# A change to a kernel

A Trainium2 kernel in raw Bass. Each change is traced through the code before it is run; then its result is given, and at the end why.

## The inputs

From the reference program:

~~~python
D_MODEL = 1024
BATCH = 1
SEQ = 512
DEPTH = 1
MIX_WIDTH = D_MODEL
POOL_WIDTH = D_MODEL // 4
POOL_WINDOWS = (2, 4, 8, 16)
POOL_GROUP = POOL_WIDTH // len(POOL_WINDOWS)
HEAD_DIM = 64
ATTN_WIDTH = MIX_WIDTH - POOL_WIDTH
N_HEADS = ATTN_WIDTH // HEAD_DIM
DILATED_CONFIGS = ((128, 1), (512, 4), (2048, 16))
BLOCK = 128
ROPE_THETA = 10000.0
IN_WIDTH = POOL_WIDTH + 3 * ATTN_WIDTH
_FF_RAW = -(-8 * D_MODEL // 3)
D_FF = ((_FF_RAW + 255) // 256) * 256
EPS = 1e-6
DEPTH_2 = 2
CHUNK = 64
N_MIXERS = 2
RET_HEADS = 4
RET_QK_DIM = 256
RET_V_DIM = 512
RET_IN = 2 * RET_HEADS * RET_QK_DIM + 2 * RET_HEADS * RET_V_DIM
SB_HEADS = 16
SB_HEAD_DIM = D_MODEL // SB_HEADS
SB_QBLOCK = 128
FFN_HIDDEN = -(-(8 * D_MODEL) // (3 * 256)) * 256
N_RET = (DEPTH_2 + 1) // 2
N_SB = DEPTH_2 // 2
_drawn_inputs = setup_inputs
def setup_inputs(seed=0):
    out = dict(first_inputs(seed))
    for name, value in second_inputs(seed + 1).items():
        if name != "x":
            out[name + "_2"] = value
    return out
def setup_inputs(seed=0):
    import zlib
    import numpy as np
    out = dict(_drawn_inputs(seed))
    spreads = {}
    factors = {'mix_norm_2': 3.348,
     'ffn_norm_2': 4.622,
     'ret_out_norm_2': 7.667,
     'sb_q_norm_2': 99.496,
     'sb_k_norm_2': 99.315}
    for name, (base, spread) in spreads.items():
        noise = np.random.default_rng([zlib.crc32(name.encode()), seed]).standard_normal(out[name].shape)
        drawn = base * np.exp(spread * noise) if base else spread * noise
        out[name] = __import__('jax').numpy.asarray(drawn.astype(out[name].dtype))
    for name, factor in factors.items():
        out[name] = (out[name] * factor).astype(out[name].dtype)
    return out
~~~

## The kernel

This version passes the check below. Parts that the changes do not touch are left out, as marked.

~~~python
from contextlib import ExitStack
import numpy as np
import concourse.bass as bass
from concourse import mybir
P = 128
T = 512
D = 1024
DC = D // P
FF = 2816
FC = FF // P
HALF = FC // 2
POOL_TILES = 2
PAIRS1 = 6
RET_H, RET_QT, RET_VT = 4, 2, 4
PAIRS3 = 8
TB = T // P
# ... lines 17 to 27 left out
U_RET = U_DOWN1 + 2 * DC
# ... lines 29 to 39 left out
G_MIX1, G_POST1, G_FFN1, G_POSTF1, G_MIX2, G_FFN2, G_MIX3, G_FFN3 = (DC * n for n in range(8))
# ... lines 41 to 53 left out
class Unit:
    def __init__(self, first, i=0, step=0):
        assert step % 2 == 0
        self.s = first % 2
        self.m = i * (step // 2) + first // 2 if step else first // 2
        self.first = first
    def __add__(self, n):
        u = Unit(self.first + n)
        u.m = self.m + ((self.first + n) // 2 - self.first // 2)
        return u
    @property
    def index(self):
        return self.m * 2 + self.s
class Steps:
    def __init__(self, eng, sem):
        self.eng, self.sem, self.base, self.n, self.start = eng, sem, 0, 0, 0
    def at(self, index, per, but=0):
        self.n = 0
        self.base = index * per + (self.start - but)
    def end(self, count=None):
        self.start += self.n if count is None else count
        self.base, self.n = self.start, 0
# ... lines 76 to 78 left out
    def wait(self, back=0):
        self.eng.wait_ge(self.sem, self.base + self.n - back)
def build(nc, ins, out_t):
    ctx = ExitStack()
    with ctx:
# ... lines 84 to 89 left out
        def scratch(tensors):
            with ExitStack() as stack:
                return [alloc(stack, *t) for t in tensors]
        X = sb("X", [P, DC, T])
        HH = sb("HH", [P, DC, T], F32R)
        HL = sb("HL", [P, DC, T], F32R)
        RAW = [sb(f"RAW{s}", [P, HALF, P]) for s in range(2)]
        WH = [sb(f"WH{s}", [P, HALF, P], F32R) for s in range(2)]
        WL = [sb(f"WL{s}", [P, HALF, P], F32R) for s in range(2)]
        RB = sb("RB", [P, T])
        ACC = sb("ACC", [P, T])
        SQ = scratch([(f"SQ{s}", [P, T]) for s in range(2)])
        ACCH, ACCL = scratch([("ACCH", [P, T], F32R), ("ACCL", [P, T], F32R)])
        sb("SQ_SPACE", [P, 2 * T])
        GAINS = sb("GAINS", [P, G_COLS])
        RBT = sb("RBT", [P, TB])
        IDENT = sb("IDENT", [P, P])
        MEAN = sb("MEAN", [P, P])
        MEANR = sb("MEANR", [P, P], F32R)
        sb("PHASE", [P, 32])
        MH, ML, G1, SG, U1, HD, F = scratch([
            ("MH", [P, FC, T], F32R), ("ML", [P, FC, T], F32R), ("G1", [P, T]), ("SG", [P, T]),
# ... lines 112 to 117 stand in the diff
            return x[:, 5:8, :].rearrange("p c (k n) -> p (c k) n", n=P)[:, 0:chunks, :]
        OWN = {U_FFN1: (RAW3[:], WH3[:], WL3[:]),
               U_OUT1 + 7: (RAW5[:], tiles_as_weights(HH, DC), tiles_as_weights(HL, DC)),
               U_DOWN1 + 15: (RAW6[:], tiles_as_weights(HH, HALF), tiles_as_weights(HL, HALF))}
        OWN_FREE = {U_FFN1: U_OUT1 + 2, U_OUT1 + 7: U_OUT1, U_DOWN1 + 15: U_DOWN1}
        BACK = {U_FFN1 + 1: 4, U_FFN1 + 2: 4, U_RET + 1: 4}
# ... lines 124 to 129 stand in the diff
        pad = 16
        (M1H, M1L, QT1, KT1, VN1, QC, RT, PR, PT, BIAS, CS1, SN1, V1, MX, NM, DEN, RD,
         UP, WA, WB, INV, DF, YT, WPOOL) = scratch([
             ("M1H", [P, DC, T], F32R), ("M1L", [P, DC, T], F32R), ("QT1", [P, 2, T]), ("KT1", [P, 2, T]),
             ("VN1", [P, 2, TB, P]), ("QC", [P, 2, T]), ("RT", [P, 2, T]), ("PR", [P, 2, WIDE]),
             ("PT", [P, 2, WIDE]), ("BIAS", [P, T]), ("CS1", [P, T]), ("SN1", [P, T]),
             ("V1", [P, T]), ("MX", [P, 2, TB]), ("NM", [P, 2, TB]), ("DEN", [P, 2, TB]), ("RD", [P, 2, TB]),
             ("UP", [P, POOL_TILES, pad + T]), ("WA", [P, pad + T]), ("WB", [P, pad + T]),
             ("INV", [P, POOL_TILES, T]), ("DF", [P, POOL_TILES, T]), ("YT", [P, T]), ("WPOOL", [P, POOL_TILES, P])])
        M2H, M2L, CS2, SN2, DECAY, QT2, KT2, SC2, VT2, O2, SG2, TA, TC = scratch([
            ("M2H", [P, RET_H * RET_VT, T], F32R), ("M2L", [P, RET_H * RET_VT, T], F32R), ("CS2", [P, T]),
            ("SN2", [P, T]), ("DECAY", [P, T]), ("QT2", [P, RET_QT, T]), ("KT2", [P, RET_QT, T]), ("SC2", [P, WIDE]),
            ("VT2", [P, TB, T]), ("O2", [P, RET_VT, T]), ("SG2", [P, RET_VT, T]), ("TA", [P, T]), ("TC", [P, T])])
# ... lines 143 to 151 left out
        _, WL4, _, RAW4, _, WH4, _ = scratch([
# ... lines 153 to 166 left out
        B = [ctx.enter_context(nc.psum_tensor(f"B{n}", [P, T], F32)) for n in range(8)]
        s_raw = [sem(f"raw_landed{s}") for s in range(2)]
        s_hi = sem("weights_hi")
        s_lo = sem("weights_lo")
        s_hi_used = sem("weights_hi_used")
        s_unit = sem("unit_done")
# ... lines 173 to 189 left out
        s_h = sem("input_ready")
# ... lines 191 to 211 left out
        def gain(base, c):
            return GAINS[:, bass.ds(c + base, 1)]
        def wait_unit(eng, u):
            eng.wait_ge(s_unit, u.index + 1)
        def split_hi(act, u, chunks):
            if not chunks:
                return
            raw, wh, _ = place(u, chunks)
            act.wait_ge(s_raw[u.s], u.m * 16 + 16)
            if isinstance(u.m, int) and u.index in OWN:
# ... lines 222 to 227 stand in the diff
                start_unit(pe, u, bank, chunks, xh, xl, before, k0, start)
                finish_unit(pe, u, bank, chunks, xh, xl, before, k0, stop)
                return
            high_part(pe, u, bank, chunks, xh, xl, k0, start)
            low_part(pe, u, bank, chunks, xh, k0, stop)
        def high_part(pe, u, bank, chunks, xh, xl, k0=0, start=True, halfway=None):
            wh = WH[u.s]
            pe.wait_ge(s_hi, u.index + 1)
            for c in range(chunks):
                if halfway is not None and c == chunks // 2:
                    halfway()
                pe.matmul(bank, wh[:, c, :], xh[:, k0 + c, :], start=(start and c == 0), stop=False)
                mm = pe.matmul(bank, wh[:, c, :], xl[:, k0 + c, :], start=False, stop=False)
            mm.then_inc(s_hi_used, 1)
        def low_part(pe, u, bank, chunks, xh, k0=0, stop=True):
            wl = WL[u.s]
            pe.wait_ge(s_lo, u.index + 1)
            for c in range(chunks):
                mm = pe.matmul(bank, wl[:, c, :], xh[:, k0 + c, :], start=False,
                               stop=(stop and c == chunks - 1))
            mm.then_inc(s_unit, 1)
        def start_unit(pe, u, bank, chunks, xh, xl, before, k0=0, start=True):
            wh, wl, lag = WH[u.s], WL[u.s], 2
            pe.wait_ge(s_hi, u.index + 1)
            for c in range(chunks - 1 + lag):
# ... lines 253 to 256 left out
                if c == lag:
                    pe.wait_ge(s_lo, u.index + 1)
                if c >= lag:
                    pe.matmul(bank, wl[:, c - lag, :], xh[:, k0 + c - lag, :], start=False, stop=False)
        def some_chunks(pe, u, bank, which, xh, xl, before, weights=None):
            wh, wl = weights or (WH[u.s], WL[u.s])
            if 0 in which:
                pe.wait_ge(s_hi, u.index + 1)
                pe.wait_ge(s_lo, u.index + 1)
# ... lines 266 to 270 left out
        def finish_unit(pe, u, bank, chunks, xh, xl, before, k0=0, stop=True, weights=None):
# ... lines 272 to 274 left out
            pe.matmul(bank, wh[:, c, :], xl[:, k0 + c, :], start=False, stop=False).then_inc(s_hi_used, 1)
            pe.matmul(bank, wl[:, c, :], xh[:, k0 + c, :], start=False, stop=stop).then_inc(s_unit, 1)
# ... lines 277 to 318 left out
        r_acc = sem("r_squares_added")
        r_sum_hi = sem("r_sum_hi")
        r_sum_lo = sem("r_sum_lo")
        r_mean = sem("r_mean_ready")
# ... lines 323 to 361 left out
        def _(sp):
            def load_unit(u, source, chunks):
                if isinstance(u.m, int) and (u.index in OWN or u.index in BACK):
                    sp.wait_ge(s_raw[u.s], u.m * 16)
                if not (isinstance(u.m, int) and (u.index < 2 or u.index in OWN)):
                    sp.wait_ge(s_lo, u.index + 1 - back(u))
                sp.dma_start(place(u, chunks)[0], source).then_inc(s_raw[u.s], 16)
            at = {False: 0, True: 0}
            first = 0
            for count, chunks, large in STRETCHES:
                stream = ins["w_large" if large else "w_small"].rearrange("u p (c n) -> u p c n", c=chunks)
                start = 0
                if first == 0:
                    sp.dma_start(GAINS[:], ins["gains"]).then_inc(s_gains, 16)
                    load_unit(Unit(0), stream[0], chunks)
                    sp.wait_ge(s_x_in[2], 16)
                    load_unit(Unit(1), stream[1], chunks)
                    load_unit(Unit(2), stream[2], chunks)
# ... lines 380 to 387 stand in the diff
                            load_unit(Unit(n, i, 2), stream[i * 2 + n], chunks)
                    for n in range(U_OUT1 + 6, U_FFN1 + 4):
                        load_unit(Unit(n), stream[n], chunks)
                    start = U_FFN1 // 2 + 2
                if first == U_DOWN1:
                    with sp.Fori(0, DC - 1) as i:
                        for n in range(2):
                            load_unit(Unit(first + n, i, 2), stream[i * 2 + n], chunks)
                    for n in (14, 15):
                        load_unit(Unit(first + n), stream[n], chunks)
                    start = DC
                if first == U_RET:
# ... lines 400 to 402 left out
                if first == U_SB:
# ... lines 404 to 406 left out
                    sp.wait_ge(b_later, (2 * PAIRS3 - 2) * 3)
                    sp.wait_ge(s_raw[0], Unit(U_LAST - 2).m * 16 + 16)
                    sp.dma_start(RAW4[:], stream[at[large] + U_LAST - U_SB]).then_inc(s_raw[0], 16)
# ... lines 410 to 417 left out
            for c in range(DC):
                sp.wait_ge(s_taken, 8 * 5 + c + 1)
                sp.dma_start(out_t[:, c, :], X[:, c, :]).then_inc(s_out, 16)
            sp.wait_ge(s_out, 16 * DC)
        @block.gpsimd
        def _(pool):
            def split_lo(u, chunks):
                raw, wh, wl = place(u, chunks)
                pool.wait_ge(s_hi, u.index + 1)
                if not (isinstance(u.m, int) and (u.index < 2 or u.index in OWN)):
                    pool.wait_ge(s_unit, u.index + 1 - back(u))
                pool.tensor_tensor(wl, raw, wh.bitcast(F32), ALU.subtract).then_inc(s_lo, 1)
# ... lines 430 to 435 left out
            stretches = cuts + [(STRETCHES[2][0] - 6, DC), (U_SB - U_DOWN2, HALF), (2, DC), (U_LAST - U_SB - 2, DC),
                                (U_DOWN3 - U_LAST, DC), (U_END - U_DOWN3, HALF)]
            for count, chunks in stretches:
                start = 0
                if first == 0:
# ... lines 441 to 451 stand in the diff
                    pool.wait_ge(b_sql, 1)
                    split_lo(Unit(U_SB + 2), chunks)
                    pool.wait_ge(b_qk, 2)
                    split_lo(Unit(U_SB + 3), chunks)
                    start = 1
                if first == U_LAST:
                    pool.wait_ge(s_hi, Unit(U_LAST).index + 1)
                    pool.wait_ge(b_z, 8 * PAIRS3)
                    pool.wait_ge(b_sp, 2 * PAIRS3)
                    pool.tensor_tensor(WL4[:], RAW4[:], WH4[:].bitcast(F32), ALU.subtract).then_inc(s_lo, 1)
                    split_lo(Unit(U_LAST + 1), chunks)
# ... lines 463 to 469 left out
        def _(pe):
            def mean_of_sum(n):
                if n == 0:
                    pe.wait_ge(s_sq_used, DC)
                    pe.matmul(B[7][:], MEAN[:], ACC[:], start=True, stop=True).then_inc(s_mean, 1)
                    return
                pe.wait_ge(s_mean_r, 1)
                pe.wait_ge(s_sum_lo, MEANS[n] - 1)
                pe.matmul(B[7][:], MEANR[:], ACCH[:], start=True, stop=False)
                pe.matmul(B[7][:], MEANR[:], ACCL[:], start=False, stop=True).then_inc(s_mean, 1)
            def ready_h(which):
                return lambda k: pe.wait_ge(s_h, 8 * which + k + 1)
            def last_by_halves(n, t, units, chunks, xh, xl, banks, means):
                outs = [(B[b][:, 0:T // 2], half) for b, half in zip(banks, (FIRST, SECOND))]
                mean_first, mean_second = (B[b][:, 0:T // 2] for b in means)
                for u in units[:-1]:
                    _, wh, wl = place(u, chunks)
                    pe.wait_ge(s_hi, u.index + 1)
                    pe.wait_ge(s_lo, u.index + 1)
                    for c in range(chunks):
# ... lines 490 to 492 left out
                        if c == chunks - 1:
                            mm.then_inc(s_hi_used, 1)
                        for out, half in outs:
                            mm = pe.matmul(out, wl[:, c, :], xh[:, c, half], start=False, stop=False)
                    mm.then_inc(s_unit, 1)
                k0, u = chunks * (len(units) - 1), units[-1]
                _, wh, wl = place(u, chunks)
                pe.wait_ge(s_hi, u.index + 1)
                pe.wait_ge(s_lo, u.index + 1)
# ... lines 502 to 511 left out
                pe.matmul(mean_first, MEAN[:], SQ[1][:, FIRST], start=False, stop=True).then_inc(f_mean, 1)
# ... lines 513 to 516 left out
                mm.then_inc(s_hi_used, 1)
                for c in range(chunks):
                    mm = pe.matmul(out, wl[:, c, :], xh[:, k0 + c, half], start=False, stop=(c == chunks - 1))
                mm.then_inc(s_unit, 1)
            def second_mean(n, bank):
                pe.wait_ge(s_squared, 8 * n + 8)
                pe.matmul(B[bank][:, 0:T // 2], MEAN[:], SQ[1][:, SECOND], start=False, stop=True).then_inc(s_sq_used, 1)
            def first_units_after_post(u0, which, n, mean):
                units = [(B[bank], *place(Unit(u0 + k))[1:]) for k, bank in enumerate((2, 3, 4))]
                pe.wait_ge(s_hi, Unit(u0 + 2).index + 1)
                pe.wait_ge(s_lo, Unit(u0 + 2).index + 1)
# ... lines 528 to 539 left out
                for c in range(DC - 1):
                    chunk(c, SECOND if c < BY_HALVES else slice(0, T), lambda: pe.wait_ge(s_h_hi, 8 * which + c + 1),
                          lambda: pe.wait_ge(s_h, 8 * which + c + 1))
                pe.wait_ge(s_h, 8 * which + DC)
                for bank, wh, _ in units:
                    pe.matmul(bank[:], wh[:, DC - 1, :], HH[:, DC - 1, :], start=False, stop=False)
                    pe.matmul(bank[:], wh[:, DC - 1, :], HL[:, DC - 1, :], start=False, stop=False).then_inc(s_hi_used, 1)
                for bank, _, wl in units:
                    pe.matmul(bank[:], wl[:, DC - 1, :], HH[:, DC - 1, :], start=False, stop=True).then_inc(s_unit, 1)
            def ffn(f, u0, before, n=None):
                def pair(i, before=None):
                    if before is None:
                        pe.wait_ge(s_gate, i + FC * f)
                    use_unit(pe, Unit(u0, i, 2), B[0][:], DC, HH, HL, before=before)
                    if before is not None and n is not None:
                        mean_of_sum(n)
                    if before is None:
                        pe.wait_ge(s_up, i + FC * f)
                    use_unit(pe, Unit(u0 + 1, i, 2), B[1][:], DC, HH, HL)
# ... lines 559 to 567 stand in the diff
                    use_unit(pe, Unit(u0 + 7), B[3][:], DC, HH, HL)
                else:
                    pair(0, before)
                with pe.Fori(4 if before is None else 1, FC) as i:
                    pair(i)
            def outputs(o, u0, per, chunks, xh, xl, before, started=0, halves=None):
                def two(i, before=None, back=1):
                    for b in range(2):
                        if before is None:
                            pe.wait_ge(s_taken, i * 2 + (8 * o + b - back))
                        for q in range(per):
                            use_unit(pe, Unit(u0 + per * b + q, i, 2 * per), B[b][:], chunks, xh, xl,
# ... lines 580 to 716 left out
            def first_unit(u, bank):
                pe.wait_ge(s_hi, u.index + 1)
                for c in range(DC + 2):
                    if c == 2:
                        pe.wait_ge(s_lo, u.index + 1)
                    if c >= 2:
                        mm = pe.matmul(bank, WL[u.s][:, c - 2, :], HH[:, c - 2, :], start=False, stop=(c == DC + 1))
                    if c < DC:
                        pe.wait_ge(s_h, c + 1)
                        pe.matmul(bank, WH[u.s][:, c, :], HH[:, c, :], start=(c == 0), stop=False)
                        hi = pe.matmul(bank, WH[u.s][:, c, :], HL[:, c, :], start=False, stop=False)
                        if c == DC - 1:
                            hi.then_inc(s_hi_used, 1)
                mm.then_inc(s_unit, 1)
# ... lines 731 to 735 left out
            use_unit(pe, Unit(1), B[3][:], DC, HH, HL)
            attn_stage(0, None)
            for j in range(1, PAIRS1):
                attn_stage(j, j - 1)
            attn_stage(None, PAIRS1 - 1)
            outputs(0, U_OUT1, 1, DC, M1H, M1L, ready_m1, started=2, halves=((1, 6), (7, 5)))
            first_units_after_post(U_FFN1, 1, 1, 5)
            ffn(0, U_FFN1, None, n=2)
# ... lines 744 to 749 stand in the diff
            def ret_head(h, first):
                def unit(n):
                    return Unit(U_RET + n, h, RET_UNITS)
                def project(n, bank):
                    use_unit(pe, unit(n), B[bank][:], DC, HH, HL)
# ... lines 755 to 766 stand in the diff
                            mm = pe.matmul(B[tb][:], xl, wh, start=False, stop=False)
                            if k == 1 and tb == TB - 1:
                                mm.then_inc(s_hi_used, 1)
                            mm = pe.matmul(B[tb][:], xh, wl, start=False, stop=(c == DC - 1))
                    mm.then_inc(s_unit, 1)
                def first_v():
                    def chunk(c, blocks, ready_hi, ready, done=False):
                        u = unit(c // 2)
                        pe.wait_ge(s_hi, u.index + 1)
                        pe.wait_ge(s_lo, u.index + 1)
                        wh, wl = (w[u.s][:, RET_VT * (c % 2):RET_VT * (c % 2 + 1), :] for w in (WH, WL))
# ... lines 778 to 786 left out
                        if done:
                            mm.then_inc(s_hi_used, 1)
                        mm = pe.matmul(B[tb][:], HH[:, c, a], wl, start=False, stop=False)
                        if done:
                            mm.then_inc(s_unit, 1)
# ... lines 792 to 796 left out
                    for c in range(4):
                        chunk(c, (2, 3) if c < BY_HALVES else range(TB), lambda: pe.wait_ge(s_h_hi, 8 * 2 + c + 1),
                              lambda: pe.wait_ge(s_h, 8 * 2 + c + 1), done=(c % 2 == 1))
# ... lines 800 to 807 left out
                else:
                    pe.wait_ge(r_sq, h * RET_VT - 3)
                    pe.wait_ge(r_g, h * RET_VT)
# ... lines 811 to 816 left out
                if not first:
                    pe.wait_ge(r_sq, h * RET_VT)
# ... lines 819 to 828 left out
                pe.wait_ge(r_v, h * TB + 1)
                project(7, 0)
                pe.wait_ge(r_v, h * TB + 2)
                project(8, 1)
                pe.wait_ge(r_v, h * TB + 3)
# ... lines 834 to 841 left out
                pe.wait_ge(r_v, h * TB + 4)
                project(10, 3)
                pe.wait_ge(r_g, h * RET_VT + 1)
                project(11, 1)
                pe.wait_ge(r_w, h * TB + 4)
                for d, bank in enumerate(SUM_BANKS):
                    values(d, bank)
            pe.wait_ge(s_taken, 8 * 2 - 1)
            ret_head(0, True)
            with pe.Fori(1, RET_H) as h:
                ret_head(h, False)
# ... lines 853 to 859 stand in the diff
            pe.wait_ge(s_taken, 8 * 3 - 1)
            ffn(1, U_FFN2, ready_h(3), n=5)
            pe.wait_ge(s_gate, 2 * FC)
            outputs(3, U_DOWN2, 2, HALF, MH, ML, lambda k: pe.wait_ge(s_m, M_BASE[3] + k + 1))
            def ready_m3(k):
                pe.wait_ge(s_m, M_BASE[4] + k + 1)
            def some_out(b, which):
                if 0 in which:
# ... lines 868 to 871 left out
                some_chunks(pe, Unit(U_OUT3 + b), B[b][:], which, M3H, M3L, ready_m3)
# ... lines 873 to 878 left out
            def stick_stage(j, jp, a, ap):
# ... lines 880 to 970 left out
                else:
# ... lines 972 to 983 left out
                    high_part(pe, u + 2, B[0][:], DC, HH, HL,
                              halfway=(lambda: head_mean(0, 7)) if a is not None else lambda: head_mean(1, 1))
# ... lines 986 to 1010 left out
        def _(act):
# ... lines 1012 to 1016 left out
            def input_hi(c, g):
                act.activation(HH[:, c, :], X[:, c, :], ACT.Copy, scale=gain(g, c)).then_inc(s_h_hi, 1)
# ... lines 1019 to 1021 left out
            def root(n):
# ... lines 1023 to 1065 left out
            def outputs_post(o, n, u0, per, chunks, gain_post, ahead, behind):
                def take_square(c, b, u):
                    act.wait_ge(s_unit, u.index + 1)
# ... lines 1069 to 1087 left out
            def after_post(t, n, last, updated, banks, means, gain_post, g, split=None):
                b0, b1 = (B[b][:, 0:T // 2] for b in banks)
                m0, m1 = (B[b][:, 0:T // 2] for b in means)
                def hi_first(c):
                    act.wait_ge(f_x, t * BY_HALVES + c + 1)
                    act.activation(HH[:, c, FIRST], X[:, c, FIRST], ACT.Copy, scale=gain(g, c)).then_inc(f_h_hi, 1)
                act.wait_ge(f_out, t + 1)
                act.wait_ge(s_sq_used, 8 * n + 6)
                act.activation(SQ[1][:, FIRST], b0, ACT.Square).then_inc(f_squared, 1)
                act.wait_ge(f_mean, t + 1)
                act.activation(ACC[:, FIRST], m0, ACT.Ln, bias=EPSC).then_inc(f_root, 1)
                act.wait_ge(f_root, t + 1)
                act.activation(RB[:, FIRST], ACC[:, FIRST], ACT.Exp, scale=-0.5).then_inc(f_rb, 1)
                hi_first(0)
                hi_first(1)
                act.wait_ge(s_unit, last + 1)
                act.activation(SQ[1][:, SECOND], b1, ACT.Square).then_inc(s_squared, 1)
                hi_first(2)
                act.wait_ge(s_sq_used, 8 * n + 8)
                act.activation(ACC[:, SECOND], m1, ACT.Ln, bias=EPSC).then_inc(s_root, 1)
                act.wait_ge(s_root, n + 1)
                act.activation(RB[:, SECOND], ACC[:, SECOND], ACT.Exp, scale=-0.5).then_inc(s_rb, 1)
                act.activation(F[:, DC - 1, FIRST], b0, ACT.Copy, scale=gain(gain_post, DC - 1))
                act.activation(F[:, DC - 1, SECOND], b1, ACT.Copy, scale=gain(gain_post, DC - 1)).then_inc(s_taken, 1)
                for c in range(DC):
                    half = SECOND if c < BY_HALVES else slice(0, T)
                    act.wait_ge(s_x_new, updated + c + 1)
                    act.activation(HH[:, c, half], X[:, c, half], ACT.Copy, scale=gain(g, c)).then_inc(s_h_hi, 1)
                    if split is not None and c in (3, 5):
                        split_hi(act, split + (c - 3) // 2, DC)
                    act.activation(SQ4[:, c, :], X[:, c, :], ACT.Square).then_inc(s_squared, 1)
# ... lines 1119 to 1135 left out
            act.copy(MEANR[:], MEAN[:]).then_inc(s_mean_r, 1)
            root(0)
            def pool_scale(t):
# ... lines 1139 to 1144 left out
                act.copy(M1H[:, t, :], YT[:]).then_inc(s_m_hi, 1)
            def attn_stage(j, a):
# ... lines 1147 to 1149 left out
                def mixed_hi(a):
                    act.wait_ge(a_pv, a + 1)
                    act.copy(M1H[:, a + POOL_TILES, :], B[7][:]).then_inc(s_m_hi, 1)
# ... lines 1153 to 1159 left out
                def swap_halves(n):
                    act.wait_ge(a_cos, j * 2 + n + 1)
                    for q in range(4):
                        o = q ^ 1
                        act.copy(QC[32 * o:32 * o + 32, n, :], B[n][32 * q:32 * q + 32, :]).then_inc(a_swapped, 1)
                def copy_probs(h):
# ... lines 1166 to 1169 left out
                    act.copy(PT[:, h, 512:1024], B[(3, 6)[h]][:]).then_inc(a_pt_act, 1)
                def copy_v():
                    act.wait_ge(a_vt, a + 1)
                    act.copy(VN1[:, ap, :, :], B[1][:].rearrange("p (t d) -> p t d", t=TB)).then_inc(a_v, 1)
# ... lines 1174 to 1202 left out
            after_post(0, 1, U_OUT1 + 7, 0, (1, 6), (7, 5), G_POST1, G_FFN1)
# ... lines 1204 to 1207 left out
            root(2)
            ffn(0, U_FFN1, HALF, ahead=((None, None), (None, Unit(U_FFN1 + 6)), (None, Unit(U_FFN1 + 7))))
            outputs_post(1, 3, U_DOWN1, 2, HALF, G_POSTF1, (U_DOWN1 + 14, U_DOWN1 + 15), (U_RET, U_RET + 1))
            after_post(1, 3, U_DOWN1 + 15, DC, (6, 5), (7, 4), G_POSTF1, G_MIX2, Unit(U_RET + 2))
            act.dma_start(CS2[:], ins["cos2"]).then_inc(r_tab, 16)
            act.dma_start(SN2[:], ins["sin2"]).then_inc(r_tab, 16)
            split_hi(act, Unit(U_RET + 4), DC)
            split_hi(act, Unit(U_RET + 5), DC)
# ... lines 1216 to 1223 stand in the diff
                act.wait_ge(r_root, h + 1)
                act.activation(ACC[:], ACC[:], ACT.Exp, scale=-0.5).then_inc(r_ro, 1)
                for d in range(RET_VT):
                    if d in (0, 2) and splits is not None:
                        split_hi(act, splits + d // 2, DC)
                    if d == 1 and after_first is not None:
                        split_hi(act, after_first, DC)
                    act.wait_ge(r_p, h * RET_VT + d + 1)
                    act.copy(M2H[:, h * RET_VT + d, :], O2[:, d, :]).then_inc(s_m_hi, 1)
            def ret_head(h):
                first = isinstance(h, int) and h == 0
# ... lines 1235 to 1238 left out
                def take_values(d, bank):
                    act.wait_ge(r_pv, h * RET_VT + d + 1)
                    act.copy(O2[:, d, :], B[bank][:]).then_inc(r_oc, 1)
                    if d >= 2:
                        act.wait_ge(r_acc, h * 3 + d - 1)
                    elif not (isinstance(h, int) and h == 0):
                        act.wait_ge(r_acc, h * 3)
                    act.activation(SQ[d % 2][:], B[bank][:], ACT.Square).then_inc(r_sq, 1)
                def silu(d):
                    act.wait_ge(r_g, h * RET_VT + d + 1)
                    act.activation(SG2[:, d, :], (TA if d % 2 == 0 else TC)[:], ACT.Silu).then_inc(r_sg, 1)
                if not first:
                    act.wait_ge(r_w, h * TB)
# ... lines 1252 to 1256 left out
                if first:
                    act.wait_ge(r_turned, 1)
                    act.copy(RBT[:], B[7][:].rearrange("p (t d) -> p t d", t=TB)[:, :, 0:1]).then_inc(r_rbt, 1)
                    act.wait_ge(r_rbt, 1)
                act.wait_ge(s_unit, unit(3).index + 1)
# ... lines 1262 to 1287 left out
            act.copy(LATER[:], TRI32[:, 0:P]).then_inc(b_tri, 1)
            act.copy(ALL[:], TRI32[:, P:2 * P]).then_inc(b_tri, 1)
            act.copy(HEADMEAN[:], HEADMEAN32).then_inc(b_tri, 1)
            act.wait_ge(s_rb, 7)
            act.dma_start(MASK[:], ins["mask"]).then_inc(b_mask, 16)
            def stick_stage(j, jp, a, ap):
# ... lines 1294 to 1312 left out
                def softplus_hi(h):
# ... lines 1314 to 1317 left out
                    act.copy(SPH[:, h, :], SP[:, h, :]).then_inc(b_hi, 1)
                def added_hi(h):
# ... lines 1320 to 1323 left out
                    act.copy(XH[:, h, 0:384], SP[:, h, 512:896]).then_inc(b_xhi, 1)
                    act.copy(XH[:, h, 384:640], SP[:, h, 1024:1280]).then_inc(b_xhi, 1)
# ... lines 1326 to 1335 left out
                def squares(n):
# ... lines 1337 to 1343 left out
                    act.copy(SQH[:], SQ3[:]).then_inc(b_sqh, 1)
                def mixed_hi(a):
                    act.wait_ge(b_pv, a + 1)
                    act.copy(M3H[:, a, :], B[7][:]).then_inc(s_m_hi, 1)
                def copy_v():
                    act.wait_ge(b_vt, jj + 1)
                    act.copy(VN3[:, jp, :, :], B[0][:].rearrange("p (t d) -> p t d", t=TB)).then_inc(b_v, 1)
# ... lines 1351 to 1394 left out
            def last_hi():
                act.wait_ge(s_raw[0], Unit(U_LAST).m * 16 + 16)
                act.wait_ge(b_later, (2 * PAIRS3 - 2) * 3)
                act.copy(WH4[:], RAW4[:]).then_inc(s_hi, 1)
# ... lines 1399 to 1418 left out
        def _(dve):
            steps = Steps(dve, s_dve)
            def zero_sum(n):
                dve.memset(ACC[:], 0.0).then_inc(s_zeroed, 1)
            def add_square(n, c, b):
# ... lines 1424 to 1427 left out
                dve.tensor_tensor(ACC[:], ACC[:], SQ[b][:], ALU.add).then_inc(s_sq_used, 1)
            def input_lo(which, c, g):
                dve.wait_ge(s_h_hi, c + (8 * which + 1))
                dve.scalar_tensor_tensor(out=HL[:, c, :], in0=X[:, c, :], scalar=gain(g, c),
                                         in1=HH[:, c, :].bitcast(F32), op0=ALU.mult,
                                         op1=ALU.subtract).then_inc(s_h, 1)
            def rnorm(n):
                dve.wait_ge(s_rb, n + 1)
            def ffn(f, u0, banks=()):
                def pair(i, gate, up):
                    wait_unit(dve, Unit(u0, i, 2))
                    dve.tensor_tensor(G1[:], gate, RB[:], ALU.mult).then_inc(s_gate, 1)
                    wait_unit(dve, Unit(u0 + 1, i, 2))
# ... lines 1441 to 1446 left out
                    dve.tensor_tensor(ML[:, i, :], HD[:], MH[:, i, :].bitcast(F32), ALU.subtract).then_inc(s_m, 1)
# ... lines 1448 to 1451 left out
            def outputs(o, n, u0, per, post, which=None, g=None, by_halves=False, third=None):
                def two(i, banks=(0, 1)):
                    for b in range(2):
                        c = i * 2 + b
                        if not post:
                            wait_unit(dve, Unit(u0 + (2 + b if by_halves else per * b + per - 1), i, 2 * per))
# ... lines 1458 to 1472 left out
            def sum_lo(n):
                dve.wait_ge(s_sum_hi, MEANS[n] - 1)
                dve.tensor_tensor(ACCL[:], ACC[:], ACCH[:].bitcast(F32), ALU.subtract).then_inc(s_sum_lo, 1)
            def add_squares(n):
                for c in range(1, DC):
                    dve.wait_ge(s_squared, 8 * n + c + 1)
                    if c == 1:
                        dve.tensor_tensor(ACC[:], SQ4[:, 0, :], SQ4[:, 1, :], ALU.add).then_inc(s_sq_used, 2)
# ... lines 1481 to 1487 stand in the diff
                    dve.tensor_tensor(X[:, c, half], X[:, c, half], F[:, c, half], ALU.add).then_inc(done, 1)
                def lo(c, half, done):
                    dve.scalar_tensor_tensor(out=HL[:, c, half], in0=X[:, c, half], scalar=gain(g, c),
                                             in1=HH[:, c, half].bitcast(F32), op0=ALU.mult,
                                             op1=ALU.subtract).then_inc(done, 1)
# ... lines 1493 to 1503 left out
                def scale_rest(c):
                    if c == DC - 1:
                        dve.wait_ge(s_taken, base + DC)
                    scale(c, rest(c), s_f)
                def update_rest(c):
                    dve.wait_ge(s_f, base + c + 1)
                    update(c, rest(c), s_x_new)
                def lo_rest(c):
                    dve.wait_ge(s_x_new, base + c + 1)
                    dve.wait_ge(s_h_hi, 8 * which + c + 1)
# ... lines 1514 to 1523 left out
                rnorm(root)
                scale_rest(0)
                scale_rest(1)
                update_rest(0)
                lo_first(2)
                for c in range(DC):
                    if c + 2 < DC:
                        scale_rest(c + 2)
# ... lines 1532 to 1537 stand in the diff
            for c in range(DC):
                dve.wait_ge(s_x_in[X_PART[c]], 16)
                input_lo(0, c, G_MIX1)
                if c == 1:
                    dve.wait_ge(s_raw[0], 16)
                    dve.wait_ge(s_hi, 1)
                    dve.tensor_tensor(WL[0][:, 0:DC, :], RAW[0][:, 0:DC, :], WH[0][:, 0:DC, :].bitcast(F32),
                                      ALU.subtract).then_inc(s_lo, 1)
# ... lines 1546 to 1561 left out
            def take_pools():
                for t in range(POOL_TILES):
                    dve.wait_ge(s_unit, t + 1)
# ... lines 1565 to 1573 left out
            def pool_differences(t):
                dve.tensor_tensor(DF[:, t, :], DF[:, t, :], UP[:, t, pad:], ALU.subtract).then_inc(p_d, 1)
            def attn_stage(j, a):
# ... lines 1577 to 1597 left out
                def mixed_lo(a):
                    dve.wait_ge(s_m_hi, PAIR_DONE[a])
                    dst = a + POOL_TILES
                    dve.tensor_tensor(M1L[:, dst, :], B[7][:], M1H[:, dst, :].bitcast(F32),
                                      ALU.subtract).then_inc(s_m, 1)
                def pool_lo(t):
                    dve.wait_ge(s_m_hi, POOL_DONE[t])
                    dve.tensor_tensor(M1L[:, t, :], YT[:], M1H[:, t, :].bitcast(F32), ALU.subtract).then_inc(s_m, 1)
# ... lines 1606 to 1669 left out
            for j in range(1, PAIRS1):
                attn_stage(j, j - 1)
            attn_stage(None, PAIRS1 - 1)
            outputs(0, 1, U_OUT1, 1, True)
            after_post(0, 0, 1, G_FFN1, 2, 1)
# ... lines 1675 to 1681 stand in the diff
            dve.tensor_tensor(SN2[:], SN2[:], RB[:], ALU.mult).then_inc(r_cs, 1)
# ... lines 1683 to 1690 stand in the diff
                    steps.done(dve.scalar_tensor_tensor(out=O2[:, d, :], in0=O2[:, d, :],
                                                        scalar=gain(G_RET, h * RET_VT + d), in1=ACC[:],
                                                        op0=ALU.mult, op1=ALU.mult))
                    dve.wait_ge(r_sg, h * RET_VT + d + 1)
                    steps.wait()
# ... lines 1696 to 1698 left out
                lo(h, RET_VT - 1)
            def ret_head(h):
                first = isinstance(h, int) and h == 0
                steps.at(h, RET_STEPS, 0 if first else RET_VT)
                def unit(n):
                    return Unit(U_RET + n, h, RET_UNITS)
                def rotate(n, dst):
# ... lines 1706 to 1712 left out
                    dve.tensor_tensor(dst[:, 0, :], TA[:], TC[:], ALU.subtract).then_inc(r_qk, 1)
# ... lines 1714 to 1721 left out
                def add_squares(d):
                    dve.wait_ge(r_sq, h * RET_VT + d + 1)
                    if d == 1:
                        dve.tensor_tensor(ACC[:], SQ[0][:], SQ[1][:], ALU.add).then_inc(r_acc, 1)
                    else:
                        dve.wait_ge(r_acc, h * 3 + d - 1)
                        dve.tensor_tensor(ACC[:], ACC[:], SQ[d % 2][:], ALU.add).then_inc(r_acc, 1)
# ... lines 1729 to 1735 left out
                if not first:
                    dve.wait_ge(r_pv, h * RET_VT)
                for n, (sb_, bank, at) in enumerate(((0, 4, 0), (1, 5, 0), (3, 5, 384), (2, 6, 0))):
                    w = t_width(sb_)
                    dve.wait_ge(r_sc, h * TB + (4 if n else 1))
                    dve.tensor_tensor(SC2[:, T_AT[sb_]:T_AT[sb_] + w], B[bank][:, at:at + w], DECAY[:, 0:w],
                                      ALU.mult).then_inc(r_w, 1)
                dve.wait_ge(r_sg, h * RET_VT + 1)
                scale(10, 3, TA, r_g)
                dve.wait_ge(r_sg, h * RET_VT + 2)
# ... lines 1746 to 1748 left out
            def lo(h, d):
# ... lines 1750 to 1752 left out
                dve.tensor_tensor(M2L[:, t, :], O2[:, d, :], M2H[:, t, :].bitcast(F32), ALU.subtract).then_inc(s_m, 1)
# ... lines 1754 to 1766 left out
            def stick_stage(j, jp, a, ap):
# ... lines 1768 to 1790 left out
                def softplus_lo(h):
                    hd = a * 2 + h
                    dve.wait_ge(b_hi, hd + 1)
                    dve.tensor_tensor(SPL[:, h, :], SP[:, h, :], SPH[:, h, :].bitcast(F32),
                                      ALU.subtract).then_inc(b_lo, 1)
# ... lines 1796 to 1803 left out
                def added_lo(h):
                    hd = a * 2 + h
                    for n, (to, at, w) in enumerate(((0, 512, 384), (384, 1024, 256))):
                        dve.wait_ge(b_xhi, hd * 2 + n + 1)
                        dve.tensor_tensor(XL[:, h, to:to + w], SP[:, h, at:at + w],
                                          XH[:, h, to:to + w].bitcast(F32), ALU.subtract).then_inc(b_xlo, 1)
                def exponent(h, pieces):
                    hd = a * 2 + h
                    for n in pieces:
# ... lines 1813 to 1816 left out
                        dve.tensor_tensor(LG[:, h, at:at + w], ZS[:, h, at:at + w], B[bank][:, o:o + w],
                                          ALU.subtract).then_inc(b_arg, 1)
                def mixed_lo(a):
                    dve.wait_ge(s_m_hi, a + (M_BASE[4] + 1))
                    dve.tensor_tensor(M3L[:, a, :], B[7][:], M3H[:, a, :].bitcast(F32), ALU.subtract).then_inc(s_m, 1)
# ... lines 1822 to 1826 left out
                def squares_lo(n):
# ... lines 1828 to 1830 left out
                    dve.tensor_tensor(SQL[:], SQ3[:], SQH[:].bitcast(F32), ALU.subtract).then_inc(b_sql, 1)
# ... lines 1832 to 1932 left out
def halves(tiles):
    n, _, k, _ = tiles.shape
# ... lines 1935 to 1946 left out
        for base, per in ((0, RET_QT), (nq, RET_QT), (2 * nq + nv, RET_VT)):
# ... lines 1948 to 1978 left out
def kernel(**inputs):
# ... lines 1980 to 1984 left out
    ins = {k.removeprefix("in_"): nc.dram_tensor(k, a.shape, mybir.dt.from_np(a.dtype), kind="ExternalInput").ap()
# ... lines 1986 to 1991 left out
~~~

## The check

Each version is built for the chip and then run in the instruction-level simulator with its race detector on. The run must end, and the outputs must be finite and agree with the reference within bounds. A version can fail by a data race, a semaphore race, a deadlock, NaN or inf, wrong values, a read of memory that it has not written, or a refusal by the build. The simulator fills memory that was never written with NaN and refuses most reads of bytes that still belong to an earlier tile.

## Change 1, to the kernel above

~~~diff
--- before.py
+++ after.py
@@ -112,6 +112,7 @@
             ("U1", [P, T]), ("HD", [P, T]), ("F", [P, DC, T])])
         _, RAW3, WH3, _, WL3 = scratch([("TILES_H", [P, FC - 4, T]), ("RAW3", [P, DC, P]), ("WH3", [P, DC, P], F32R),
                                         ("TILES_L", [P, FC - 2, T]), ("WL3", [P, DC, P], F32R)])
+        _, RAW7 = scratch([("TILES_M1H", [P, DC * T]), ("RAW7", [P, DC, P])])
         _, RAW5 = scratch([("UP_TO_PR", [P, 26 * T]), ("RAW5", [P, DC, P])])
         _, RAW6 = scratch([("ALL_TILES", [P, 2 * FC * T]), ("RAW6", [P, HALF, P])])
         def tiles_as_weights(x, chunks):
@@ -124,6 +125,8 @@
         def place(u, chunks=DC):
             if isinstance(u.m, int) and u.index in OWN:
                 return OWN[u.index]
+            if isinstance(u.m, int) and u.index == 4:
+                return RAW7[:], WH[0][:, 0:DC, :], WL[0][:, 0:DC, :]
             return tuple(t[u.s][:, 0:chunks, :] for t in (RAW, WH, WL))
         def back(u):
             return BACK.get(u.index, 2) if isinstance(u.m, int) else 2
@@ -222,6 +225,8 @@
                 act.wait_ge(s_unit, OWN_FREE[u.index])
             elif not (isinstance(u.m, int) and u.index < 2):
                 act.wait_ge(s_hi_used, u.index + 1 - back(u))
+            if isinstance(u.m, int) and u.index == 4:
+                act.wait_ge(s_lo, 3)
             act.copy(wh, raw).then_inc(s_hi, 1)
         def use_unit(pe, u, bank, chunks, xh, xl, k0=0, start=True, stop=True, before=None):
             if before is not None:
@@ -380,8 +385,11 @@
                     sp.wait_ge(s_x_in[X_PARTS - 1], 16)
                     for dst, name in CONSTS:
                         sp.dma_start(dst, ins[name]).then_inc(s_const, 16)
+                    sp.wait_ge(s_raw[0], Unit(2).m * 16 + 16)
+                    sp.dma_start(RAW7[:], stream[4]).then_inc(s_raw[0], 16)
                     load_unit(Unit(3), stream[3], chunks)
-                    start = 2
+                    load_unit(Unit(5), stream[5], chunks)
+                    start = 3
                 if first == 0:
                     with sp.Fori(start, (U_OUT1 + 6) // 2) as i:
                         for n in range(2):
@@ -441,11 +449,16 @@
                     pool.wait_ge(s_h, DC)
                     split_lo(Unit(1), chunks)
                     pool.wait_ge(s_sq_used, DC)
-                    start = 1
+                    for n in range(2, 6):
+                        split_lo(Unit(n), chunks)
+                    start = 3
                 if first in (U_OUT1 + 6, U_DOWN1 + 14, U_RET):
                     for n in range(count):
+                        if first + n in (U_RET + 2, U_RET + 3):
+                            continue
                         if first + n == U_RET + 4:
                             pool.wait_ge(s_sq_used, 8 * 4 + 8)
+                            pool.wait_ge(s_lo, Unit(U_RET + 4).index)
                         split_lo(Unit(first + n), chunks)
                     start = count // 2
                 if first == U_SB + 2:
@@ -559,9 +572,9 @@
                 if before is None:
                     pe.wait_ge(s_taken, 8)
                     use_unit(pe, Unit(u0 + 3), B[5][:], DC, HH, HL)
-                    use_unit(pe, Unit(u0 + 4), B[0][:], DC, HH, HL)
-                    high_part(pe, Unit(u0 + 5), B[1][:], DC, HH, HL, halfway=lambda: mean_of_sum(n))
-                    low_part(pe, Unit(u0 + 5), B[1][:], DC, HH)
+                    high_part(pe, Unit(u0 + 4), B[0][:], DC, HH, HL, halfway=lambda: mean_of_sum(n))
+                    low_part(pe, Unit(u0 + 4), B[0][:], DC, HH)
+                    use_unit(pe, Unit(u0 + 5), B[1][:], DC, HH, HL)
                     pe.wait_ge(s_gate, 1)
                     use_unit(pe, Unit(u0 + 6), B[2][:], DC, HH, HL)
                     pe.wait_ge(s_up, 1)
@@ -744,6 +757,10 @@
             pe.wait_ge(s_gate, FC)
             outputs(1, U_DOWN1, 2, HALF, MH, ML, lambda k: pe.wait_ge(s_m, M_BASE[1] + k + 1), halves=((6, 5), (7, 4)))
             def head_mean(h):
+                if isinstance(h, int):
+                    pe.wait_ge(r_acc, h * 3 + 3)
+                    pe.matmul(B[7][:], MEAN[:], ACC[:], start=True, stop=True).then_inc(r_mean, 1)
+                    return
                 pe.wait_ge(r_sum_lo, h + 1)
                 pe.matmul(B[7][:], MEANR[:], ACCH[:], start=True, stop=False)
                 pe.matmul(B[7][:], MEANR[:], ACCL[:], start=False, stop=True).then_inc(r_mean, 1)
@@ -755,12 +772,30 @@
                 def project_v(n):
                     u = unit(n)
                     pe.wait_ge(s_hi, u.index + 1)
+                    if first:
+                        for k in range(2):
+                            c = 2 * n + k
+                            pe.wait_ge(s_h, 8 * 2 + c + 1)
+                            wh = WH[u.s][:, RET_VT * k:RET_VT * (k + 1), :]
+                            for tb in range(TB):
+                                for x in (HH, HL):
+                                    mm = pe.matmul(B[tb][:], x[:, c, P * tb:P * tb + P], wh, start=False, stop=False)
+                            if k == 1:
+                                mm.then_inc(s_hi_used, 1)
+                            if n == 2 or k == 1:
+                                pe.wait_ge(s_lo, u.index + 1)
+                                for kl in (k,) if n == 2 else range(2):
+                                    cl = 2 * n + kl
+                                    wl = WL[u.s][:, RET_VT * kl:RET_VT * (kl + 1), :]
+                                    for tb in range(TB):
+                                        mm = pe.matmul(B[tb][:], HH[:, cl, P * tb:P * tb + P], wl, start=False,
+                                                       stop=(cl == DC - 1))
+                        mm.then_inc(s_unit, 1)
+                        return
                     pe.wait_ge(s_lo, u.index + 1)
                     for k in range(2):
                         c = 2 * n + k
                         wh, wl = (w[u.s][:, RET_VT * k:RET_VT * (k + 1), :] for w in (WH, WL))
-                        if first:
-                            pe.wait_ge(s_h, 8 * 2 + c + 1)
                         for tb in range(TB):
                             xh, xl = (x[:, c, P * tb:P * tb + P] for x in (HH, HL))
                             pe.matmul(B[tb][:], xh, wh, start=(c == 0), stop=False)
@@ -853,7 +888,7 @@
             pe.wait_ge(r_sq, RET_H * RET_VT - 3)
             pe.wait_ge(r_g, RET_H * RET_VT)
             def ready_m2(k):
-                if k == 5:
+                if k == 4:
                     head_mean(RET_H - 1)
                 pe.wait_ge(s_m, M_BASE[2] + k + 1)
             outputs_by_halves(2, U_RETO, DC, M2H, M2L, ready_m2)
@@ -1216,8 +1251,9 @@
             sum_hi(4)
             root(4)
             def ret_tail(h, splits, after_first=None):
-                act.wait_ge(r_acc, h * 3 + 3)
-                act.copy(ACCH[:], ACC[:]).then_inc(r_sum_hi, 1)
+                if not isinstance(h, int):
+                    act.wait_ge(r_acc, h * 3 + 3)
+                    act.copy(ACCH[:], ACC[:]).then_inc(r_sum_hi, 1)
                 act.preload_act_table_set(LOG_EXP)
                 act.wait_ge(r_mean, h + 1)
                 act.activation(ACC[:], B[7][:], ACT.Ln, bias=EPSC, scale=D / (RET_VT * P)).then_inc(r_root, 1)
@@ -1481,7 +1517,13 @@
                     else:
                         dve.wait_ge(s_sq_used, 8 * n + c)
                         dve.tensor_tensor(ACC[:], ACC[:], SQ4[:, c, :], ALU.add).then_inc(s_sq_used, 1)
-            def after_post(t, base, which, g, n, root):
+            def weights_lo(u):
+                raw, wh, wl = place(u)
+                dve.wait_ge(s_hi, u.index + 1)
+                dve.wait_ge(s_unit, u.index - 1)
+                dve.wait_ge(s_lo, u.index)
+                dve.tensor_tensor(wl, raw, wh.bitcast(F32), ALU.subtract).then_inc(s_lo, 1)
+            def after_post(t, base, which, g, n, root, lows={}):
                 def scale(c, half, done):
                     dve.tensor_tensor(F[:, c, half], F[:, c, half], RB[:, half], ALU.mult).then_inc(done, 1)
                 def update(c, half, done):
@@ -1532,6 +1574,8 @@
                     if c + 1 < DC:
                         update_rest(c + 1)
                     lo_rest(c)
+                    if c in lows:
+                        weights_lo(Unit(lows[c]))
                 add_squares(n)
                 sum_lo(n)
             dve.wait_ge(s_gains, 16)
@@ -1675,7 +1719,7 @@
             rnorm(2)
             ffn(0, U_FFN1, ((2, 3), (4, 5), (0, 1), (2, 3)))
             outputs(1, 3, U_DOWN1, 2, True)
-            after_post(1, DC, 2, G_MIX2, 4, 3)
+            after_post(1, DC, 2, G_MIX2, 4, 3, lows={3: U_RET + 2, 7: U_RET + 3})
             rnorm(4)
             dve.wait_ge(r_tab, 32)
             dve.tensor_tensor(CS2[:], CS2[:], RB[:], ALU.mult).then_inc(r_cs, 1)
@@ -1683,8 +1727,9 @@
             dve.wait_ge(r_cs, 2)
             RET_STEPS = 2 * 3 + RET_VT
             def ret_tail(h):
-                dve.wait_ge(r_sum_hi, h + 1)
-                dve.tensor_tensor(ACCL[:], ACC[:], ACCH[:].bitcast(F32), ALU.subtract).then_inc(r_sum_lo, 1)
+                if not isinstance(h, int):
+                    dve.wait_ge(r_sum_hi, h + 1)
+                    dve.tensor_tensor(ACCL[:], ACC[:], ACCH[:].bitcast(F32), ALU.subtract).then_inc(r_sum_lo, 1)
                 dve.wait_ge(r_ro, h + 1)
                 for d in range(RET_VT):
                     dve.wait_ge(r_oc, h * RET_VT + d + 1)
~~~

### Trace

1. Hunks, in order.
 - RAW7: a new `[P, DC, P]` alias behind `TILES_M1H`, `[P, DC*T]`.
 - `place`: unit 4 now has raw RAW7 with WH[0]/WL[0].
 - `split_hi`: unit 4 gains a wait `s_lo >= 3`.
 - Sync queue: unit 4 is loaded early, unit 5 is explicit, `start = 3`.
 - Pool queue: units 2 to 5 are unrolled; U_RET+2 and +3 are skipped; a wait on `s_lo` is added at U_RET+4.
 - PE `ffn`: `mean_of_sum(n)` moves from unit u0+5 to u0+4.
 - PE `head_mean`: an int head uses MEAN and ACC directly, B[7], `r_acc`, `r_mean`.
 - PE `project_v`: for the first head, low products come later.
 - PE `ready_m2`: the trigger moves from 5 to 4.
 - ACT and DVE `ret_tail`: int heads skip the ACCH/ACCL split.
 - DVE `weights_lo` is added inside `after_post(1, ...)`, at c=3 and c=7.

2. RAW7 bytes. The filler is 8*512*4 = 16384 bytes and RAW7 is 8*128*4 = 4096. In the attention layout M1H is also 16384 bytes, so RAW7 covers M1L chunks 0 and 1 (2048 bytes each). Is anything there before the load? The printed attention layout first uses those bytes in `pool_lo(t)`, which writes `M1L[:, t, :]`. RAW3 starts at 18*2048 = 36864, beyond RAW7. The early load overwrites nothing live in the printed layouts.

3. Can `pool_lo(0)` overwrite RAW7 before the Pool queue has read it for unit 4? `pool_lo` waits for `s_m_hi` at POOL_DONE[t]; its place inside `attn_stage` is left out. PE projects units 0 and 1, then runs `attn_stage(0, None)`. If units 2, 3, 4 are q, k, v of pair 0, a DVE wait on unit 4 (`s_unit >= 5`) follows `s_lo >= 5`, after both readers. The printed lines show no earlier `pool_lo`; the exact call is left out, so this remains a risk without a shown fault.

4. `s_raw[0]` counts. Unit 0 gives 16 and unit 2 gives 32. `sp.wait_ge(s_raw[0], Unit(2).m * 16 + 16)` is a wait for 32, so unit 4 is issued only after unit 2 has landed. The Trainium skill warns that two DMAs in flight on one semaphore can satisfy a wait early; that wait prevents it. Unit 4 brings 48, and ACT waits 2*16+16 = 48. Unit 6 waits `s_lo >= 5`, after unit 4's low split, and its RAW[0] was last read by unit 2. On the odd side unit 3 waits `s_lo >= 2` and unit 5 waits `s_lo >= 4`. The loop from i=3 begins with units 6 and 7, so none is lost or doubled.

5. Could ACT overwrite WH[0] while the Pool queue still reads it for unit 2? Formerly the unit 4 load waited for `s_lo >= 3`; the load no longer does, but `act.wait_ge(s_lo, 3)` now does. PE's high reads are covered by `s_hi_used >= 3`. The Pool queue's unit 4 reads RAW7 through `place`, waits `s_hi >= 5` and `s_unit >= 3`, and then its own loop resumes at unit 6. The new ACT wait adds no cycle: the low split of unit 2 was already needed transitively.

6. `mean_of_sum(2)` at u0+4, halfway c=4. It waits for `s_sum_lo`. Could ACT's sum be behind a split needing u0+4's high part? Unit u0+6 would need that, and it is named in `ahead` of `ffn(0, ...)`, after `root(2)`. Units u0+4 and u0+5 need only u0+2 and u0+3 high parts. The few ACT lines before `root(2)` are left out. B[7] was last read as m0; the sum chain follows that through RB and X updates. No cycle is visible.

7. `weights_lo(U_RET+2)` at c=3. It waits `s_hi >= U_RET+3`, `s_unit >= U_RET+1`, `s_lo >= U_RET+2`. ACT splits U_RET+2 after its c=3 copy; `update_rest(4)` has already run on DVE, so X chunk 3 is ready. `s_unit` needs PE's chunk 1, which needs `s_h >= 18`; DVE has passed `lo_rest(3)`, giving 20. The raw load waits `s_lo >= U_RET+1`, from the Pool queue. No deadlock.

8. `weights_lo(U_RET+3)` at c=7. ACT splits it at c=5, after `s_hi_used >= U_RET+2`, which PE reaches at chunk 3 (`s_h >= 20`). `s_unit >= U_RET+2` is the same unit's low part. Are `s_lo` increments by two engines ordered? Pool finishes U_RET+1, DVE waits U_RET+2 and then U_RET+3, and Pool resumes after `s_lo >= U_RET+4`. Every handover is a wait on the preceding count. RAW[0] and WH[0] are refilled for U_RET+4 only after `s_lo >= U_RET+3`.

9. `project_v`, first. `first_v` takes chunks 0 to 3, so n=2, 3 remain and `start=False` accumulates onto opened banks. At n=2: high 4, low 4, high 5, low 5. At n=3: high 6, high 7, then low 6 and 7. Each product occurs once, and `stop` falls at cl=7, the last write of each bank. `s_hi_used` rises at k=1 after the last high matmul and `s_unit` after the last low. The wait for U_RET+2's low weights depends on DVE's c=3 step, not on a later PE result.

10. Int heads. PE runs head 0 without a tail and heads 1 to 3 in `Fori`, so loop tails are symbolic and use ACCH/ACCL; `head_mean(RET_H - 1)` is int. ACT and DVE calls are left out, but their matching test selects the same path for a final int tail. For head 3 the wait is `r_acc >= 12`, meaning all three additions. `r_mean` becomes 4, matching ACT's h+1. ACT's Ln then overwrites ACC only after PE's read. MEAN and ACC are both plain fp32 tensors, as in `mean_of_sum(0)`.

11. At k=4, does `head_mean` wait on work behind it? Head 3's values were issued on PE before the output phase, so squares and additions proceed on ACT and DVE. `r_acc >= 12` follows the last squares, hence the value-bank reads. The matmul writes B[7] as before, one chunk earlier. The mean still precedes chunks 12 to 15, which need head 3's result.

12. Weighing: counts, buffers and accumulation groups close on the printed lines. The riskiest new access is the RAW7 load over M1L; the 32 wait orders its semaphore and `s_lo >= 5` before PE's use of unit 4 orders its readers, while the later `pool_lo` placement is left out. The forecast is a pass, with a data race there as the main alternative.

Verdict before the run: it passes the check (chance of passing: 79 in 100).

### Result

The version passed the check. It also gave the right result on a Trainium2 chip.

## Why change 1 passed

A near version failed with a data race:

~~~text
RaceCondition: Single-core race (core 0)
WRITE(WH0) without proper synchronization with prior op READ(WH0) which is Pool instruction #11, but this WRITE is only synchronized with Pool instructions through #10.
Prior Instruction I-363 :  PL TensorTensor wait:S[unit_done]>=1 out=[dt.float32r@WL0_set:[[1408, 128], [1, 1024]]] in=[dt.float32@RAW0_set:[[1408, 128], [1, 1024]], dt.float32@WH0_set:[[1408, 128], [1, 1024]]] op=AluOpType.subtract  update:S[weights_lo]++1
Current Instruction I-5647 : ACT TensorCopy wait:S[weights_hi_used]>=3 out=[dt.float32r@WH0_set:[[1408, 128], [1, 1024]]] in=[dt.float32@RAW7_set:[[1024, 128], [1, 1024]]]  update:S[weights_hi]++1
~~~

From that version to this one:

~~~diff
--- before.py
+++ after.py
@@ -226,4 +226,6 @@
             elif not (isinstance(u.m, int) and u.index < 2):
                 act.wait_ge(s_hi_used, u.index + 1 - back(u))
+            if isinstance(u.m, int) and u.index == 4:
+                act.wait_ge(s_lo, 3)
             act.copy(wh, raw).then_inc(s_hi, 1)
         def use_unit(pe, u, bank, chunks, xh, xl, k0=0, start=True, stop=True, before=None):
~~~

The easiest place to break is the reuse of `WH[0]` by unit 4. In the passing kernel, unit 4's load waited for `s_lo >= 4+1-2 = 3` in `load_unit`, and ACT's copy waited for that load on `s_raw`. So the low split of unit 2, which reads `WH[0]`, was finished before the copy wrote it.

The change loads unit 4 into `RAW7` early, with only `sp.wait_ge(s_raw[0], Unit(2).m * 16 + 16)`, that is 32. That shows unit 2's data has landed, not that the Pool queue has read its high weights. `s_hi_used >= 3` covers only PE's high reads.

The near version shows the gap. I-363 is the Pool subtract reading `WH0_set`, with `S[unit_done]>=1`, which is unit 2 (2+1-2). I-5647 is ACT's copy from `RAW7_set` into `WH0_set` with `S[weights_hi_used]>=3`, which is unit 4. The detector says the write is synchronized with Pool only through #10, while the read is #11.

The only differing lines, `if isinstance(u.m, int) and u.index == 4:` and `act.wait_ge(s_lo, 3)`, restore the order: the third `s_lo` increment belongs to unit 2. The rule, a write must be ordered after earlier reads, comes from the message. The near version on a chip: not run.

The trace in hindsight. The forecast was right. Step 5 decided it: it saw that the load had lost its `s_lo >= 3` and that `act.wait_ge(s_lo, 3)` replaces it, which is the pair the near version's message names. The counts hold on recount: 32 and 48 on `s_raw[0]`, 12 on `r_acc`, and `U_RET+2` to `U_RET+4` on `s_lo`. Step 3 rested on an "If" about pair 0's units and on the left-out place of `pool_lo`; step 6 on left-out ACT lines; step 8 on left-out loads of the U_RET stretch; step 10 on left-out tail calls. The simulator run found no fault from them, and the chip gave the right result.

To carry over. When a load moves to its own buffer and drops its wait, check whether that wait also protected, through the load, the overwrite of a buffer still shared, here `WH[0]`, against every reader and not only PE.
